# A change to a kernel

A Trainium2 kernel in raw Bass. Each change is traced through the code before it is run; then its result is given, and at the end why.

## The inputs

From the reference program:

~~~python
D_MODEL = 1024
BATCH = 1
SEQ = 1024
DEPTH = 1
CHUNK = 64
Q_BLOCK = 128
PLE_DIM = 256
D_FF = 4 * D_MODEL
EPS = 1e-6
GLA_HEADS = 4
GLA_DK = D_MODEL // 16
GLA_DV = D_MODEL // 8
GLA_GATE_RANK = 16
GLA_TAU = 16.0
GLA_WIDTH = GLA_HEADS * GLA_DV
MLA_HEADS = 8
MLA_NOPE = 64
MLA_ROPE = 32
MLA_V = 64
MLA_QK = MLA_NOPE + MLA_ROPE
MLA_Q_RANK = 256
MLA_KV_RANK = 128
MLA_WIDTH = MLA_HEADS * MLA_V
ROPE_THETA = 10000.0
D_MIX = GLA_WIDTH + MLA_WIDTH
IN_SPLITS = (GLA_HEADS * GLA_DK, GLA_HEADS * GLA_DK, GLA_WIDTH, GLA_GATE_RANK,
             GLA_WIDTH, MLA_Q_RANK, MLA_KV_RANK, MLA_ROPE)
D_IN = (GLA_HEADS * GLA_DK * 2 + GLA_WIDTH * 2 + GLA_GATE_RANK
        + MLA_Q_RANK + MLA_KV_RANK + MLA_ROPE)
POOL_WINDOWS = (2, 4, 8, 16)
N_POOL_GROUPS = len(POOL_WINDOWS)
POOL_WIDTH = D_MODEL // 2
POOL_GC = POOL_WIDTH // N_POOL_GROUPS
HEAD_DIM = 64
N_Q_HEADS = (D_MODEL // 2) // HEAD_DIM
N_KV_HEADS = 2
GROUP = N_Q_HEADS // N_KV_HEADS
WINDOW = 128
BLOCK = 128
def setup_inputs(seed=0):
    out = dict(first_inputs(seed))
    for name, value in second_inputs(seed + 1).items():
        if name != "x":
            out[name + "_2"] = value
    return out
def setup_inputs(seed=0):
    import zlib
    import numpy as np
    out = dict(_drawn_inputs(seed))
    spreads = {}
    factors = {'gla_gate_b': 2.89,
     'mla_q_norm': 6.879,
     'mla_kv_norm': 3.632,
     'qk_norm_q': 6.492,
     'qk_norm_k': 6.408,
     'ple_norm': 14.731,
     'b_ple_gate': 14.937,
     'b_in_2': 4.556,
     'attn_sinks_2': 8.0,
     'gla_gate_w2': 3.274,
     'gla_out_norm': 3.25}
    for name, (base, spread) in spreads.items():
        noise = np.random.default_rng([zlib.crc32(name.encode()), seed]).standard_normal(out[name].shape)
        drawn = base * np.exp(spread * noise) if base else spread * noise
        out[name] = __import__('jax').numpy.asarray(drawn.astype(out[name].dtype))
    for name, factor in factors.items():
        out[name] = (out[name] * factor).astype(out[name].dtype)
    return out
~~~

## The kernel

This version passes the check below. Parts that the changes do not touch are left out, as marked.

~~~python
import math
from contextlib import ExitStack
import concourse.bass as bass
import numpy as np
from concourse import mybir
F32 = mybir.dt.float32
F32R = mybir.dt.float32r
I32 = mybir.dt.int32
ACT = mybir.ActivationFunctionType
ALU = mybir.AluOpType
AX_X = mybir.AxisListType.X
P = 128
S = 1024
D = 1024
DT = D // P
HALF = 512
# ... lines 17 to 21 left out
MH, NOPE, ROPE, QKD = 8, 64, 32, 96
LEVELS = [32, 16, 8, 4, 2, 1]
PIECES = [(qt, c0, min((qt + 1) * P - c0, HALF)) for qt in range(WIN) for c0 in range(0, (qt + 1) * P, HALF)]
PIECES_T = [(half, kt, max(half * HALF, kt * P), (half + 1) * HALF - max(half * HALF, kt * P))
            for half in range(2) for kt in range(4 * half + 4)]
HD, NQ, NKV = 64, 8, 2
# ... lines 28 to 36 stand in the diff
def build(nc, t):
    ctx = ExitStack()
    with ctx:
        base = (nc.sbuf_base + 31) // 32 * 32
        nc.bump_sbuf(int(207.75 * 1024) + base - nc.sbuf_base)
        def at(name, shape, kb, dt=F32):
            return nc.alloc_sbuf_tensor_at(name, shape, dt, offset=base + int(kb * 1024))
        def sem(name):
            return ctx.enter_context(nc.semaphore(name))
        XB, PB, QB_, WB, TB, RB, CB = 0, 32, 96, 160, 184, 192, 204
        X = at("X", [P, DT, S], XB)
        opP_hi, opP_lo = at("opP_hi", [P, DT, S], PB, F32R), at("opP_lo", [P, DT, S], PB + 32, F32R)
        opQ_hi, opQ_lo = at("opQ_hi", [P, DT, S], QB_, F32R), at("opQ_lo", [P, DT, S], QB_ + 32, F32R)
        w_stage = at("w_stage", [P, 2, 1024], WB)
        w_hi, w_lo = at("w_hi", [P, 2, 1024], WB + 8, F32R), at("w_lo", [P, 2, 1024], WB + 16, F32R)
        T = at("T", [P, 2, S], TB)
        R = at("R", [P, S], RB)
        ssq = at("ssq", [P, S], RB + 4)
        sqs = at("sqs", [P, S], RB + 8)
        ones = at("ones", [P, P], CB)
        ident = at("ident", [P, P], CB + 0.5)
        col = at("col", [P, NCOL], CB + 1)
        small = at("small", [P, 64], CB + 1.5)
        eps_c, one_c, halfpi_c = small[:, 0:1], small[:, 1:2], small[:, 2:3]
# ... lines 61 to 63 left out
        Z = at("Z", [P, 16, S], QB_)
# ... lines 65 to 68 left out
        QE = [at("QE0", [P, 2, WIN, 2, CHUNK], QB_ + 40), at("QE1", [P, 2, WIN, 2, CHUNK], PB + 48)]
# ... lines 70 to 110 left out
        vb2 = at("vb2", [P, 2, 2, P], QB_ + 61)
        mask2 = at("mask2", [P, 2, 256], TB)
        qb2 = at("qb2", [P, 2, 4, P], RB + 8)
        wpool = at("wpool", [P, 4, P], RB + 4)
        icnt = at("icnt", [P, 4, 16], CB + 1.75)
# ... lines 116 to 121 stand in the diff
        w_landed = [sem("w_landed0"), sem("w_landed1")]
        w_hi_done, w_lo_done = sem("w_hi_done"), sem("w_lo_done")
        mm_done, evac_done = sem("mm_done"), sem("evac_done")
        operand_hi, operand_ready = sem("operand_hi"), sem("operand_ready")
        sq_done, ssq_done, stat_done, r_done = sem("sq_done"), sem("ssq_done"), sem("stat_done"), sem("r_done")
        x_landed = [sem(f"x_landed{k}") for k in range(DT)]
        x_back = [sem("x_back0"), sem("x_back1")]
        p_landed, cst_landed, ones_set = sem("p_landed"), sem("cst_landed"), sem("ones_set")
        pp_mm, pp_evac, pp_spilled = sem("pp_mm"), sem("pp_evac"), sem("pp_spilled")
        act_step, dve_step, pool_step = sem("act_step"), sem("dve_step"), sem("pool_step")
        relu_sq = sem("relu_sq")
        pp_back, gated, pp_used, x_upd = sem("pp_back"), sem("gated"), sem("pp_used"), sem("x_upd")
        y_stored = sem("y_stored")
        g = {n: sem("gla_" + n) for n in (
            "consts", "w2", "zero", "logit", "lin", "soft", "cum", "exps", "kdec", "ln", "tr", "trc", "upd", "states",
            "lexp", "lq", "lk", "lmm", "lcp", "out", "oraw", "sq", "nst", "rn", "sig", "gated", "normed", "fin")}
        m = {n: sem("mla_" + n) for n in (
            "w0", "w1", "wv", "misc", "consts", "stat", "r", "lat", "angle", "sin", "job", "jev", "sq", "rr", "nrm",
            "swap", "swn", "rope", "scores", "corner", "red", "mx", "st", "exp", "pv", "inv", "ofree", "krot", "ln")}
# ... lines 141 to 147 stand in the diff
            def __init__(self, eng, steps):
                self.eng, self.steps, self.n = eng, steps, 0
            def __call__(self, ins):
                ins.then_inc(self.steps, 1)
                self.n += 1
                self.eng.wait_ge(self.steps, self.n)
        def tile(ap, n):
            return ap[:, n, :] if isinstance(n, int) else ap[:, bass.ds(n, 1), :].rearrange("p a b -> p (a b)")
        def stream(eng, b0, n, body, n0=0, begun=0):
            with eng.Fori(begun, n // 2) as i:
                for j in range(2):
                    body(i * 2 + (b0 + j), i + b0 // 2, i * 2 + (n0 + j), j)
        def started(step):
            def body(b, turn, n, slot):
                return step(b, turn, n, slot, split_next=False)
            return body
        def normed(eng, b0, n, step, n0=0):
            started(step)(b0, b0 // 2, n0, 0)
            step(b0 + 1, b0 // 2, n0 + 1, 1)
            if n > 2:
                stream(eng, b0, n, step, n0, 1)
# ... lines 169 to 178 stand in the diff
            sp.wait_ge(evac_done, B_WOUT)
            def head_weights(h, slot):
                if not isinstance(h, int) or h >= 2:
                    sp.wait_ge(m["job"], h * 12 - 20)
                sp.dma_start(wq_h[:, slot, :], t["w_uq"][bass.ds(h * P, P), :]).then_inc(m[f"w{slot}"], 16)
                sp.dma_start(wk_h[:, slot, :], t["w_uk"][bass.ds(h * P, P), :]).then_inc(m[f"w{slot}"], 16)
            def swap(h, slot):
                sp.wait_ge(m["nrm"], h * 2 + 2)
                if not isinstance(h, int) or h >= 1:
                    sp.wait_ge(m["rope"], h)
                sp.dma_start(SW[64:80, :, :], QK[80:96, slot, :, :]).then_inc(m["swap"], 16)
                sp.dma_start(SW[80:96, :, :], QK[64:80, slot, :, :]).then_inc(m["swap"], 16)
# ... lines 191 to 199 left out
            sp.wait_ge(m["st"], 12 * MH + 1)
            def residual(k, turn, slot):
                if not isinstance(k, int):
                    sp.wait_ge(x_back[slot], turn * 16)
                sp.dma_start(tile(X, k), t["xT"][bass.ds(k * P, P), :]).then_inc(x_back[slot], 16)
            residual(0, 0, 0)
            residual(1, 0, 1)
            with sp.Fori(0, 3) as i:
# ... lines 208 to 218 stand in the diff
            pool.dma_start(col[:, :], t["cols"]).then_inc(cst_landed, 16)
            pool.dma_start(ident[:, :], t["ident"]).then_inc(cst_landed, 16)
            pool.dma_start(p_f[:, :, :], t["pT"].rearrange("(k p) n -> p k n", p=P)).then_inc(p_landed, 16)
            for k in range(DT):
                pool.dma_start(X[:, k, :], t["xT"][k * P:(k + 1) * P, :]).then_inc(x_landed[k], 16)
            pool.memset(ones[:, :], 1.0).then_inc(ones_set, 1)
            pool.memset(eps_c, EPS).then_inc(ones_set, 1)
# ... lines 226 to 229 left out
            pool.wait_ge(ssq_done, 9)
# ... lines 231 to 233 left out
            pool.wait_ge(stat_done, 1)
# ... lines 235 to 288 left out
            for sw, n in ((swq[:, :, :], 4), (swk[:, :].unsqueeze(1), 1)):
                pool.tensor_tensor(sw, sw, bc(tabS[:, :].unsqueeze(1), [P, n, S]), ALU.mult).then_inc(s["swn"], 1)
            pool.wait_ge(s["pool"], 4)
            pool.dma_start(mask2[:, :, :], t["mask2"]).then_inc(s["consts"], 16)
            pool.wait_ge(mm_done, B_WO2)
# ... lines 294 to 313 stand in the diff
            def w_high(b, turn, slot):
                act.wait_ge(w_landed[slot], turn * 16 + 16)
                if not isinstance(b, int) or b >= 2:
                    act.wait_ge(mm_done, b - 1)
                act.activation(w_hi[:, slot, :], w_stage[:, slot, :], ACT.Copy).then_inc(w_hi_done, 1)
            def settle(done=ones_set, value=4):
                act.wait_ge(done, value)
            def next_high(b, turn, slot):
                w_high(b + 1, turn + slot, 1 - slot)
            def square_free(norm, n):
                act.wait_ge(ssq_done, n + (9 * norm + 1))
            def square(src, norm, n, waited=False):
                if not waited:
                    square_free(norm, n)
                act.activation(sqs[:, :], src, ACT.Square).then_inc(sq_done, 1)
            def one(ap, n):
                return ap[:, n:n + 1] if isinstance(n, int) else ap[:, bass.ds(n, 1)]
            def high(hi, src, cbase, n):
                settle()
                act.activation(tile(hi, n), src, ACT.Copy, scale=one(col, n + cbase)).then_inc(operand_hi, 1)
            def inverse_root(norm, users_done):
                if users_done is not None:
                    act.wait_ge(evac_done, users_done)
                act.wait_ge(stat_done, norm + 1)
                link(act.activation(R[:, :], banks(4, 2), ACT.Ln, scale=1.0 / D, bias=eps_c))
                act.activation(R[:, :], R[:, :], ACT.Exp, scale=-0.5).then_inc(r_done, 1)
# ... lines 340 to 414 left out
            def evacuate(h, slot, j):
                bank, half = 6 + j % 2, slice(j % 2 * HALF, (j % 2 + 1) * HALF)
# ... lines 417 to 483 left out
            def mlp(b0, hi, count0, last_group_steps):
                def up(gi):
                    def body(b, turn, n, slot, split_next=True):
                        if split_next:
                            next_high(b, turn, slot)
                        act.wait_ge(relu_sq, gi * 8 + n + (count0 + 1))
                        settle()
                        act.activation(tile(hi, n), T[:, slot, :], ACT.Copy).then_inc(operand_hi, 1)
                    return body
# ... lines 493 to 505 left out
            def down1():
                def body(b, turn, n, slot):
                    next_high(b, turn, slot)
                    act.wait_ge(evac_done, b + 1)
                    square_free(2, n)
                    high(opQ_hi, tile(X, n), C_PLE, n)
                    square(tile(X, n), 2, n, True)
# ... lines 513 to 537 left out
            for gi in range(4):
                act.wait_ge(s["pmm"], gi + 1)
                act.activation(X[:, gi, :], banks(2 * (gi % 2), 2), ACT.Copy,
                               scale=col[:, C_POOLS + gi:C_POOLS + gi + 1]).then_inc(s["y"], 1)
# ... lines 542 to 604 left out
            def merged(i, first):
                for j in range(2):
                    for q in range(3):
# ... lines 608 to 612 left out
                        if q < 2:
                            act.wait_ge(evac_done, i * 6 + (B_MRG + o + 1))
                            settle()
                            act.activation(T[:, q, :], T[:, q, :], ACT.Sigmoid,
                                           bias=one(col, i * 2 + (C_BIN + 10 + 8 * q + j))).then_inc(s["sig"], 1)
            merged(0, True)
            with act.Fori(1, 4) as i:
                merged(i, False)
            for k in range(DT):
                act.wait_ge(s["mrg"], k + 2)
# ... lines 623 to 655 stand in the diff
            def w_low(b, turn, slot):
                v.wait_ge(w_hi_done, b + 1)
                v.tensor_tensor(w_lo[:, slot, :], w_stage[:, slot, :], w_hi[:, slot, :].bitcast(F32), ALU.subtract)\
                 .then_inc(w_lo_done, 1)
            def next_low(b, turn, slot):
                w_low(b + 1, turn, 1 - slot)
            def one(ap, n):
                return ap[:, n:n + 1] if isinstance(n, int) else ap[:, bass.ds(n, 1)]
            def low(hi, lo, src, count, n, cbase=None):
                v.wait_ge(operand_hi, n + (count + 1))
                h = tile(hi, n).bitcast(F32)
                if cbase is None:
                    ins = v.tensor_tensor(tile(lo, n), src, h, ALU.subtract)
                else:
                    ins = v.scalar_tensor_tensor(tile(lo, n), src, one(col, n + cbase), h, ALU.mult, ALU.subtract)
                ins.then_inc(operand_ready, 1)
            def add_square(norm, n):
                v.wait_ge(ssq_done, n + (9 * norm + 1))
                v.wait_ge(sq_done, n + (8 * norm + 1))
                v.tensor_tensor(ssq[:, :], ssq[:, :], sqs[:, :], ALU.add).then_inc(ssq_done, 1)
            def zero_squares(norm):
                if norm:
                    v.wait_ge(stat_done, norm)
                v.memset(ssq[:, :], 0.0).then_inc(ssq_done, 1)
# ... lines 680 to 755 left out
            def factors(lv):
# ... lines 757 to 764 left out
                for par in range(2):
                    r = slice(64 * par, 64 * par + 64)
                    dst = QE[lv % 2][r, :, :, par, :].rearrange("p a w t -> p (a w) t").rearrange("p x (n l) -> p x n l", l=size)
# ... lines 768 to 888 left out
                    v.tensor_tensor(gr, gr, o, ALU.mult).then_inc(g["fin"], 1)
# ... lines 890 to 944 left out
                def up(gi):
                    def body(b, turn, n, slot, split_next=True):
                        if split_next:
                            next_low(b, turn, slot)
                        v.wait_ge(mm_done, b + 1)
                        v.wait_ge(operand_hi, gi * 8 + n + (ready0 - 1))
                        tt = T[:, slot, :]
                        v.tensor_tensor(tt, banks(2 * slot, 2), R[:, :], ALU.mult).then_inc(evac_done, 1)
                        v.wait_ge(evac_done, b + 1)
                        v.scalar_tensor_tensor(tt, tt, 0.0, tt, ALU.max, ALU.mult).then_inc(relu_sq, 1)
                        v.wait_ge(relu_sq, gi * 8 + n + (count0 + 1))
                        v.wait_ge(operand_hi, gi * 8 + n + (ready0 + 1))
                        v.tensor_tensor(tile(lo, n), tt, tile(hi, n).bitcast(F32), ALU.subtract).then_inc(operand_ready, 1)
                    return body
# ... lines 959 to 974 left out
            def acc_down(b, turn, n, slot):
                next_low(b, turn, slot)
                v.wait_ge(mm_done, b + 1)
                v.tensor_tensor(tile(X, n), tile(X, n), banks(2 * slot, 2), ALU.add).then_inc(evac_done, 1)
            def first_down(b, turn, n, slot):
# ... lines 980 to 982 left out
            def down1():
                def body(b, turn, n, slot):
                    acc_down(b, turn, n, slot)
                    v.wait_ge(evac_done, b + 1)
                    low(opQ_hi, opQ_lo, tile(X, n), O_GATE, n, C_PLE)
                    add_square(2, n)
# ... lines 989 to 1015 left out
            def pooled(gi):
# ... lines 1017 to 1019 left out
                src, step, slot = u, 1, 0
                while step < width:
                    dst = T[:, slot, :]
# ... lines 1023 to 1025 left out
                    src, step, slot = dst, step * 2, 1 - slot
# ... lines 1027 to 1085 left out
            def merged(i, first):
                for j in range(2):
                    n = i * 2 + j
                    for q in range(2):
# ... lines 1090 to 1095 left out
                        v.wait_ge(mm_done, b + 1)
                        v.wait_ge(s["mrg"], n + 1)
                        v.tensor_tensor(T[:, q, :], banks(2 * (o % 2), 2), R[:, :], ALU.mult).then_inc(evac_done, 1)
# ... lines 1099 to 1101 left out
                    v.wait_ge(mm_done, b + 1)
                    v.wait_ge(s["sig"], n * 2 + 2)
                    v.tensor_tensor(T[:, 0, :], T[:, 0, :], banks(4, 2), ALU.mult).then_inc(s["ptmp"], 1)
                    v.tensor_tensor(T[:, 1, :], T[:, 1, :], banks(6, 2), ALU.mult).then_inc(s["ptmp"], 1)
                    v.wait_ge(s["ptmp"], n * 2 + 2)
                    v.sem_inc(evac_done, 1)
                    v.tensor_tensor(tile(X, n), T[:, 0, :], T[:, 1, :], ALU.add).then_inc(s["mrg"], 1)
            merged(0, True)
            with v.Fori(1, 4) as i:
                merged(i, False)
# ... lines 1112 to 1157 stand in the diff
                for x, k in enumerate(ks):
                    if ready is not None:
                        pe.wait_ge(operand_ready, ready(k))
                    wh = w_hi[:, wslot, wcols(k if by_tile else x)]
                    wl = w_lo[:, wslot, wcols(k if by_tile else x)]
                    for weight, operand in ((wh, hi), (wh, lo), (wl, hi)):
                        for half in range(2):
                            mm = pe.matmul(ps[:, psum + half, :], weight, operand[:, k, half * HALF:(half + 1) * HALF],
                                           start=(begin and x == 0 and weight is wh and operand is hi),
                                           stop=(end and x == len(ks) - 1 and weight is wl))
                return mm
            def wcols(x):
                return slice(x * P, (x + 1) * P)
            def dense(hi, lo, ready, ks=range(DT)):
                def body(b, turn, n, slot, split_next=True):
                    pe.wait_ge(w_lo_done, b + 1)
                    pe.wait_ge(evac_done, b - 1)
                    product(2 * slot, slot, wcols, hi, lo, ks, ready, True).then_inc(mm_done, 1)
                return body
            def statistic(norm):
                pe.wait_ge(ssq_done, 9 * norm + 9)
                if norm:
                    pe.wait_ge(r_done, norm)
                for half in range(2):
                    mm = pe.matmul(ps[:, 4 + half, :], ones[:, :], ssq[:, half * HALF:(half + 1) * HALF], start=True, stop=True)
                mm.then_inc(stat_done, 1)
# ... lines 1184 to 1254 left out
            def updates(pr):
                for c in range(NCH):
                    toks = slice(64 * (c % 2), 64 * (c % 2) + 64)
                    bank = 4 + 2 * (c % 2) + (c // 2) // 4
# ... lines 1259 to 1280 left out
            def outputs(h):
                pr, r = h // 2, slice(64 * (h % 2), 64 * (h % 2) + 64)
                for w in range(WIN):
                    dst = banks(2 * h, 2)[:, w * P:(w + 1) * P]
# ... lines 1285 to 1345 left out
            def scores_t(h, slot, more, u):
                half, kt, q0, width = PIECES_T[u]
# ... lines 1348 to 1356 left out
            def values(h, slot, u):
                half, kt, q0, width = PIECES_T[u]
# ... lines 1359 to 1392 left out
            def mlp(b0, norm, ahi, alo, a0, hhi, hlo, h0, first):
                up = dense(ahi, alo, lambda k: a0 + k + 1)
                def down(gi):
                    return dense(hhi, hlo, lambda k: gi * 8 + (h0 + k + 1))
                def run(gi, off, step):
                    with pe.Fori(0, 4) as i:
                        for j in range(2):
                            step(gi * 16 + i * 2 + (b0 + off + j), None, None, j)
                first(up)
                run(0, 8, down(0))
                with pe.Fori(1, 4) as gi:
                    run(gi, 0, up)
                    run(gi, 8, down(gi))
# ... lines 1406 to 1464 left out
            with pe.Fori(0, 4) as i:
                for j in range(2):
                    for q in range(2):
                        o = 3 * j + q
                        b = i * 6 + (B_MRG + o)
                        dense(opP_hi, opP_lo, None)(b, None, None, o % 2)
                    o = 3 * j + 2
                    b = i * 6 + (B_MRG + o)
                    pe.wait_ge(w_lo_done, b + 1)
                    pe.wait_ge(s["mrg"], i * 2 + (j + 1))
# ... lines 1475 to 1501 stand in the diff
    def blocks(w):
        k, n = w.shape
        return w.reshape(k // P, P, n // P, P).transpose(2, 1, 0, 3).reshape(n // P * P, k // P * P)
    w_in = f["w_in"][0]
    q, k, v, low, r, cq, ckv, kr = np.split(w_in, np.cumsum([256, 256, 512, 16, 512, 256, 128]), axis=1)
    z = np.zeros((D, 48), np.float32)
    misc = np.concatenate([low, z, kr, z[:, :32]], axis=1)
# ... lines 1509 to 1512 left out
    def mlp(up, down):
        u, out = blocks(up), []
        for gi in range(4):
            out += [u[gi * 1024:(gi + 1) * 1024], blocks(down[gi * 1024:(gi + 1) * 1024])]
        return out
# ... lines 1518 to 1525 left out
    stream = np.concatenate(
# ... lines 1527 to 1546 left out
    for lv, size in enumerate(LEVELS):
        tt = np.concatenate([np.arange(n * 2 * size + size, (n + 1) * 2 * size) for n in range(P // (2 * size))])
# ... lines 1549 to 1584 left out
~~~

## The check

Each version is built for the chip and then run in the instruction-level simulator with its race detector on. The run must end, and the outputs must be finite and agree with the reference within bounds. A version can fail by a data race, a semaphore race, a deadlock, NaN or inf, wrong values, a read of memory that it has not written, or a refusal by the build. The simulator fills memory that was never written with NaN and refuses most reads of bytes that still belong to an earlier tile.

## Change 1, to the kernel above

~~~diff
--- before.py
+++ after.py
@@ -28,9 +28,11 @@
 POOL_W = (2, 4, 8, 16)
 NEG = -1e30
 B_PP, B_WIN, B_WOUT, B_MLP1 = 0, 2, 18, 26
-B_GATE, B_WIN2, B_MRG, B_WO2, B_MLP2, B_END = 90, 98, 108, 132, 140, 204
-O_PP, O_WIN, O_WOUT, O_UP1, O_H1, O_GATE, O_WIN2, O_Y, O_WO2, O_UP2, O_H2 = (
-    0, 2, 10, 18, 26, 58, 66, 74, 82, 90, 98)
+B_GATE, B_WIN2, B_MRG, B_WO2 = 90, 98, 108, 132
+B_WO2B, B_UPA, B_UPB, B_DN0, B_G1, B_DNA, B_DNB, B_END = 140, 148, 156, 164, 172, 212, 220, 228
+STREAM_ROWS = ((26, 140, 0), (140, 156, 8), (156, 220, 16), (220, 228, 24))
+O_PP, O_WIN, O_WOUT, O_UP1, O_H1, O_GATE, O_WIN2, O_Y, O_WO2, O_H2 = (
+    0, 2, 10, 18, 26, 58, 66, 74, 82, 90)
 C_ATTN, C_MLP, C_PLE, C_BPLE, C_MIXPRE, C_MIXPOST, C_MLPPRE, C_MLPPOST = range(0, 64, 8)
 C_BIN, C_POOLS, C_GATEB, C_GOUT, C_QN, C_KVN, C_QKQ, C_QKK, C_SINK = 64, 90, 94, 96, 97, 99, 100, 101, 102
 NCOL = 110
@@ -116,6 +118,10 @@
         m8, e8, d8, r8 = (small[:, 48 + 0:56], small[:, 56:64], small[:, 8:16], small[:, 16:24])
         nm8 = small[:, 24:32]
         Xre = at("Xre", [P, DT, S], PB + 32)
+        mix_sum, mix_sq = at("mix_sum", [P, HALF], RB + 4), at("mix_sq", [P, HALF], RB + 6)
+        res_sum, res_sq = at("res_sum", [P, HALF], RB + 8), at("res_sq", [P, HALF], RB + 10)
+        mix_r = [T[:, 1, HALF:S], T[:, 0, HALF:S]]
+        end_r = [R[:, 0:HALF], R[:, HALF:S]]
         ps = ctx.enter_context(nc.psum_tensor("ps", [P, 8, HALF], F32))
         def banks(a, n):
             return ps[:, a:a + n, :].rearrange("p a b -> p (a b)")
@@ -141,7 +147,11 @@
         s = {n: sem("swa_" + n) for n in (
             "consts", "z", "pool", "ptmp", "pmm", "y", "vtr", "vtc", "zero", "swap", "rope", "swn", "blk", "vb", "qk", "sc", "mx",
             "exp", "den", "tra", "tca", "pv", "on", "otr", "otc", "spill", "sig", "mrg", "mt", "sqsum", "scaled")}
-        fin, normed_out, x2_spilled = [sem("fin0"), sem("fin1")], sem("normed_out"), sem("x2_spilled")
+        x2_spilled = sem("x2_spilled")
+        n4 = {n: sem("mix_" + n) for n in ("sq", "sum", "stat", "ln", "r", "scaled", "x2")}
+        n5 = {n: sem("res_" + n) for n in ("hi", "ready", "sq", "sum", "stat", "ln", "r")}
+        n6 = {n: sem("end_" + n) for n in ("sq", "sum", "stat", "ln", "r", "normed", "out")}
+        h0 = {n: sem("ffa_" + n) for n in ("relu", "hi", "ready")}
         def bc(ap, shape):
             return ap.to_broadcast(shape)
         class Link:
@@ -169,10 +179,11 @@
         block = ctx.enter_context(nc.Block())
         @block.sync
         def _(sp):
-            def load(b, turn, n, slot):
+            def load(b, turn, n, slot, rows_back=0):
                 if not (isinstance(b, int) and b < 2):
                     sp.wait_ge(w_lo_done, b - 1)
-                sp.dma_start(w_stage[:, slot, :], t["w_stream"][bass.ds(b * P, P), :]).then_inc(w_landed[slot], 16)
+                sp.dma_start(w_stage[:, slot, :], t["w_stream"][bass.ds(b * P - rows_back * P, P), :])\
+                  .then_inc(w_landed[slot], 16)
             load(0, 0, 0, 0)
             load(1, 0, 1, 1)
             stream(sp, 2, B_WOUT, load)
@@ -208,11 +219,12 @@
                 for j in range(2):
                     load(i * 2 + (B_WOUT + 2 + j), None, None, j)
                     residual(i * 2 + (2 + j), i + 1, j)
-            stream(sp, B_WOUT + 8, B_END - B_WOUT - 8, load)
+            for first, end, back in STREAM_ROWS:
+                stream(sp, first, end - first, lambda b, turn, n, slot: load(b, turn, n, slot, back))
             for k in range(DT):
-                sp.wait_ge(fin[k % 2], k // 2 + 1)
-                sp.dma_start(t["out"][k * P:(k + 1) * P, :], X[:, k, :]).then_inc(y_stored, 16)
-            sp.wait_ge(y_stored, 16 * DT)
+                sp.wait_ge(n6["out"], DT + k + 1)
+                sp.dma_start(t["out"][k * P:(k + 1) * P, HALF:S], X[:, k, HALF:S]).then_inc(y_stored, 16)
+            sp.wait_ge(y_stored, 16 * 2 * DT)
         @block.gpsimd
         def _(pool):
             link = Link(pool, pool_step)
@@ -294,20 +306,37 @@
             pool.wait_ge(s["spill"], 16)
             for k in range(DT):
                 pool.dma_start(Xre[:, k, :], t["x_spill"][k * P:(k + 1) * P, :]).then_inc(x_landed[k], 16)
-            for k in range(DT):
-                pool.wait_ge(s["scaled"], k + 1)
-                pool.wait_ge(x_landed[k], 32)
-                pool.tensor_tensor(X[:, k, :], X[:, k, :], Xre[:, k, :], ALU.add).then_inc(s["mt"], 1)
-            pool.wait_ge(s["mt"], DT)
-            pool.dma_start(t["x_spill"].rearrange("(k p) n -> p k n", p=P), X[:, :, :]).then_inc(x2_spilled, 16)
-            pool.wait_ge(x2_spilled, 16)
-            pool.wait_ge(mm_done, B_MLP2 + 56)
+            def residual_half(half):
+                c = slice(half * HALF, (half + 1) * HALF)
+                for k in range(DT):
+                    pool.wait_ge(n4["scaled"], half * DT + k + 1)
+                    pool.wait_ge(x_landed[k], 32)
+                    pool.tensor_tensor(X[:, k, c], X[:, k, c], Xre[:, k, c], ALU.add).then_inc(n4["x2"], 1)
+                    if k == 0:
+                        pool.sem_inc(n5["sum"], 1)
+                    if k >= 2:
+                        square_in(half, k - 1)
+                square_in(half, DT - 1)
+            def square_in(half, k):
+                pool.wait_ge(n5["sq"], half * DT + k + 1)
+                pool.wait_ge(n5["sum"], half * DT + k)
+                pool.tensor_tensor(res_sum[:, :], res_sum[:, :], res_sq[:, :], ALU.add).then_inc(n5["sum"], 1)
+            residual_half(0)
+            pool.wait_ge(n4["x2"], DT)
+            pool.dma_start(t["x_spill"].rearrange("(k p) n -> p k n", p=P)[:, :, 0:HALF], X[:, :, 0:HALF]).then_inc(x2_spilled, 16)
+            residual_half(1)
+            pool.wait_ge(n4["x2"], 2 * DT)
+            pool.dma_start(t["x_spill"].rearrange("(k p) n -> p k n", p=P)[:, :, HALF:S], X[:, :, HALF:S]).then_inc(x2_spilled, 16)
+            pool.wait_ge(x2_spilled, 32)
+            pool.wait_ge(mm_done, B_DNA)
             for k in range(DT):
                 pool.dma_start(Xre[:, k, :], t["x_spill"][k * P:(k + 1) * P, :]).then_inc(x_landed[k], 16)
-            for k in range(1, DT, 2):
-                pool.wait_ge(normed_out, k + 1)
+            for k in range(DT):
+                pool.wait_ge(n6["normed"], k + 1)
                 pool.wait_ge(x_landed[k], 48)
-                pool.tensor_tensor(X[:, k, :], X[:, k, :], Xre[:, k, :], ALU.add).then_inc(fin[1], 1)
+                pool.tensor_tensor(X[:, k, 0:HALF], X[:, k, 0:HALF], Xre[:, k, 0:HALF], ALU.add).then_inc(n6["out"], 1)
+                pool.wait_ge(n6["out"], k + 1)
+                pool.dma_start(t["out"][k * P:(k + 1) * P, 0:HALF], X[:, k, 0:HALF]).then_inc(y_stored, 16)
         @block.scalar
         def _(act):
             link = Link(act, act_step)
@@ -623,33 +652,94 @@
                 if k == 0:
                     act.wait_ge(mm_done, B_WO2)
                 act.activation(opQ_hi[:, k, :], X[:, k, :], ACT.Copy).then_inc(operand_hi, 1)
-            def wo2_step(b, turn, n, slot):
-                next_high(b, turn, slot)
-                act.wait_ge(evac_done, b + 1)
-                square(tile(X, n), 4, n)
-            act.wait_ge(operand_ready, O_UP2)
-            stream(act, B_WO2, 8, wo2_step)
-            next_high(B_MLP2, B_MLP2 // 2, 0)
-            inverse_root(4, B_MLP2)
-            for k in range(DT):
-                act.wait_ge(s["mt"], k + 1)
-                high(opP_hi, X[:, k, :], C_MLPPRE, k)
+            def half_root(norm, half, bank, dst):
+                act.wait_ge(norm["stat"], half + 1)
+                act.activation(dst, ps[:, bank, :], ACT.Ln, scale=1.0 / D, bias=eps_c).then_inc(norm["ln"], 1)
+                act.wait_ge(norm["ln"], half + 1)
+                act.activation(dst, dst, ACT.Exp, scale=-0.5).then_inc(norm["r"], 1)
+            def cols_of(half):
+                return slice(half * HALF, (half + 1) * HALF)
+            def mix_square(half, n):
+                if n >= 2:
+                    act.wait_ge(n4["sum"], half * DT + n)
+                elif half and n == 0:
+                    act.wait_ge(n4["stat"], 1)
+                act.activation((mix_sq if n else mix_sum)[:, :], X[:, n, cols_of(half)], ACT.Square).then_inc(n4["sq"], 1)
+            def res_high(half, k):
+                act.wait_ge(n4["x2"], half * DT + k + 1)
+                settle()
+                act.activation(opP_hi[:, k, cols_of(half)], X[:, k, cols_of(half)], ACT.Copy,
+                               scale=col[:, C_MLPPRE + k:C_MLPPRE + k + 1]).then_inc(n5["hi"], 1)
                 if k >= 2:
-                    act.wait_ge(s["sqsum"], k - 1)
-                act.activation((sqs if k % 2 == 0 else ssq)[:, :], X[:, k, :], ACT.Square).then_inc(sq_done, 1)
-            act.wait_ge(s["scaled"], DT)
-            inverse_root(5, B_MLP2)
-            def down2():
-                def body(b, turn, n, slot):
-                    next_high(b, turn, slot)
-                    act.wait_ge(evac_done, b + 1)
-                    square(tile(X, n), 6, n)
-                stream(act, B_MLP2 + 56, 6, body)
-                body(B_END - 2, B_END // 2 - 1, 6, 0)
-                act.wait_ge(evac_done, B_END)
-                square(X[:, 7, :], 6, 7)
-            mlp(B_MLP2, opQ_hi, 32, down2)
-            inverse_root(6, B_END)
+                    act.wait_ge(n5["sum"], half * DT + k)
+                elif half and k == 0:
+                    act.wait_ge(n5["stat"], 1)
+                act.activation((res_sq if k else res_sum)[:, :], X[:, k, cols_of(half)], ACT.Square).then_inc(n5["sq"], 1)
+            def ffa_high(half, n, slot):
+                act.wait_ge(h0["relu"], half * DT + n + 1)
+                settle()
+                act.activation(opQ_hi[:, n, cols_of(half)], T[:, slot, cols_of(half)], ACT.Copy).then_inc(h0["hi"], 1)
+            for n in range(DT):
+                next_high(B_WO2 + n, (B_WO2 + n) // 2, n % 2)
+                act.wait_ge(evac_done, B_WO2 + n + 1)
+                mix_square(0, n)
+            for n in range(DT):
+                next_high(B_WO2B + n, (B_WO2B + n) // 2, n % 2)
+                if n == 0:
+                    half_root(n4, 0, 4, mix_r[0])
+                act.wait_ge(evac_done, B_WO2B + n + 1)
+                mix_square(1, n)
+                if n:
+                    res_high(0, n - 1)
+            for n in range(DT):
+                next_high(B_UPA + n, (B_UPA + n) // 2, n % 2)
+                if n == 0:
+                    res_high(0, DT - 1)
+                    half_root(n4, 1, 5, mix_r[1])
+                    half_root(n5, 0, 6, end_r[0])
+                if n:
+                    res_high(1, n - 1)
+                ffa_high(0, n, n % 2)
+            for n in range(DT):
+                next_high(B_UPB + n, (B_UPB + n) // 2, n % 2)
+                if n == 0:
+                    res_high(1, DT - 1)
+                    half_root(n5, 1, 7, end_r[1])
+                ffa_high(1, n, n % 2)
+            def down_split(first):
+                stream(act, first, 8, lambda b, turn, n, slot: next_high(b, turn, slot))
+            def up_split(gi):
+                with act.Fori(0, 4) as i:
+                    for j in range(2):
+                        next_high(gi * 16 + i * 2 + (B_G1 - 16 + j), gi * 8 + i + (B_G1 - 16) // 2, j)
+                        act.wait_ge(relu_sq, gi * 8 + i * 2 + (j + 25))
+                        settle()
+                        act.activation(tile(opQ_hi, i * 2 + j), T[:, j, :], ACT.Copy).then_inc(operand_hi, 1)
+            down_split(B_DN0)
+            with act.Fori(1, 3) as gi:
+                up_split(gi)
+                with act.Fori(0, 4) as i:
+                    for j in range(2):
+                        next_high(gi * 16 + i * 2 + (B_G1 - 8 + j), gi * 8 + i + (B_G1 - 8) // 2, j)
+            up_split(3)
+            def end_square(half, n):
+                if n >= 2:
+                    act.wait_ge(n6["sum"], half * DT + n)
+                elif half and n == 0:
+                    act.wait_ge(n6["stat"], 1)
+                act.activation((mix_sq if n else mix_sum)[:, :], X[:, n, cols_of(half)], ACT.Square).then_inc(n6["sq"], 1)
+            for n in range(DT):
+                next_high(B_DNA + n, (B_DNA + n) // 2, n % 2)
+                act.wait_ge(evac_done, B_DNA + n + 1)
+                end_square(0, n)
+            for n in range(DT):
+                if n < DT - 1:
+                    next_high(B_DNB + n, (B_DNB + n) // 2, n % 2)
+                if n == 0:
+                    half_root(n6, 0, 4, end_r[0])
+                act.wait_ge(evac_done, B_DNB + n + 1)
+                end_square(1, n)
+            half_root(n6, 1, 5, end_r[1])
         @block.vector
         def _(v):
             link = Link(v, dve_step)
@@ -1112,46 +1202,121 @@
             v.wait_ge(s["mrg"], DT + 1)
             for k in range(DT):
                 low(opQ_hi, opQ_lo, X[:, k, :], O_WO2, k)
-            zero_squares(4)
-            def wo2_step(b, turn, n, slot):
-                next_low(b, turn, slot)
+            def cols_of(half):
+                return slice(half * HALF, (half + 1) * HALF)
+            def mix_in(b, half, n):
+                next_low(b, None, n % 2)
                 v.wait_ge(mm_done, b + 1)
-                v.tensor_copy(tile(X, n), banks(2 * slot, 2)).then_inc(evac_done, 1)
-                add_square(4, n)
-            stream(v, B_WO2, 8, wo2_step)
-            next_low(B_MLP2, None, 0)
-            v.wait_ge(r_done, 5)
-            v.wait_ge(evac_done, B_MLP2)
-            v.wait_ge(ssq_done, 45)
-            v.sem_inc(ssq_done, 9)
-            def scaled(k):
-                v.scalar_tensor_tensor(X[:, k, :], X[:, k, :], col[:, C_MIXPOST + k:C_MIXPOST + k + 1], R[:, :],
-                                       ALU.mult, ALU.mult).then_inc(s["scaled"], 1)
-            scaled(0)
-            scaled(1)
+                v.tensor_copy(X[:, n, cols_of(half)], ps[:, 2 * (n % 2) + half, :]).then_inc(evac_done, 1)
+                if n:
+                    v.wait_ge(n4["sq"], half * DT + n + 1)
+                    v.wait_ge(n4["sum"], half * DT + n)
+                    v.tensor_tensor(mix_sum[:, :], mix_sum[:, :], mix_sq[:, :], ALU.add).then_inc(n4["sum"], 1)
+                else:
+                    v.sem_inc(n4["sum"], 1)
+            def scale_mix(half, k):
+                if k == 0:
+                    v.wait_ge(n4["r"], half + 1)
+                v.wait_ge(evac_done, B_WO2 + half * DT + k + 1)
+                v.scalar_tensor_tensor(X[:, k, cols_of(half)], X[:, k, cols_of(half)],
+                                       col[:, C_MIXPOST + k:C_MIXPOST + k + 1], mix_r[half], ALU.mult, ALU.mult)\
+                 .then_inc(n4["scaled"], 1)
+            def res_low(half, k):
+                v.wait_ge(n5["hi"], half * DT + k + 1)
+                v.scalar_tensor_tensor(opP_lo[:, k, cols_of(half)], X[:, k, cols_of(half)],
+                                       col[:, C_MLPPRE + k:C_MLPPRE + k + 1],
+                                       opP_hi[:, k, cols_of(half)].bitcast(F32), ALU.mult, ALU.subtract)\
+                 .then_inc(n5["ready"], 1)
+            def ffa(b, half, n):
+                slot, c = n % 2, cols_of(half)
+                v.wait_ge(mm_done, b + 1)
+                if n >= 2:
+                    v.wait_ge(h0["hi"], half * DT + n - 1)
+                v.tensor_tensor(T[:, slot, c], ps[:, 2 * slot + half, :], end_r[half], ALU.mult).then_inc(evac_done, 1)
+                v.wait_ge(evac_done, b + 1)
+                v.scalar_tensor_tensor(T[:, slot, c], T[:, slot, c], 0.0, T[:, slot, c], ALU.max, ALU.mult)\
+                 .then_inc(h0["relu"], 1)
+                v.wait_ge(h0["hi"], half * DT + n + 1)
+                v.wait_ge(h0["relu"], half * DT + n + 1)
+                v.tensor_tensor(opQ_lo[:, n, c], T[:, slot, c], opQ_hi[:, n, c].bitcast(F32), ALU.subtract)\
+                 .then_inc(h0["ready"], 1)
+            for n in range(DT):
+                mix_in(B_WO2 + n, 0, n)
+            for n in range(DT):
+                mix_in(B_WO2B + n, 1, n)
+                scale_mix(0, n)
+                if n:
+                    res_low(0, n - 1)
+            for n in range(DT):
+                next_low(B_UPA + n, None, n % 2)
+                if n == 0:
+                    res_low(0, DT - 1)
+                    v.wait_ge(n5["r"], 1)
+                scale_mix(1, n)
+                ffa(B_UPA + n, 0, n)
+                if n:
+                    res_low(1, n - 1)
+            for n in range(DT):
+                next_low(B_UPB + n, None, n % 2)
+                if n == 0:
+                    res_low(1, DT - 1)
+                    v.wait_ge(n5["r"], 2)
+                ffa(B_UPB + n, 1, n)
+            v.wait_ge(x2_spilled, 32)
+            stream(v, B_DN0, 8, first_down)
+            def up_rest(gi):
+                with v.Fori(0, 4) as i:
+                    for j in range(2):
+                        b = gi * 16 + i * 2 + (B_G1 - 16 + j)
+                        tt, n = T[:, j, :], i * 2 + j
+                        next_low(b, None, j)
+                        v.wait_ge(mm_done, b + 1)
+                        v.wait_ge(operand_hi, gi * 8 + n + (O_H2 - 9))
+                        v.tensor_tensor(tt, banks(2 * j, 2), R[:, :], ALU.mult).then_inc(evac_done, 1)
+                        v.wait_ge(evac_done, b + 1)
+                        v.scalar_tensor_tensor(tt, tt, 0.0, tt, ALU.max, ALU.mult).then_inc(relu_sq, 1)
+                        v.wait_ge(relu_sq, gi * 8 + n + 25)
+                        v.wait_ge(operand_hi, gi * 8 + n + (O_H2 - 7))
+                        v.tensor_tensor(tile(opQ_lo, n), tt, tile(opQ_hi, n).bitcast(F32), ALU.subtract)\
+                         .then_inc(operand_ready, 1)
+            v.wait_ge(h0["hi"], 2 * DT)
+            with v.Fori(1, 3) as gi:
+                up_rest(gi)
+                with v.Fori(0, 4) as i:
+                    for j in range(2):
+                        acc_down(gi * 16 + i * 2 + (B_G1 - 8 + j), None, i * 2 + j, j)
+            up_rest(3)
+            def end_in(b, half, n):
+                if b < B_END - 1:
+                    next_low(b, None, n % 2)
+                v.wait_ge(mm_done, b + 1)
+                v.tensor_tensor(X[:, n, cols_of(half)], X[:, n, cols_of(half)], ps[:, 2 * (n % 2) + half, :], ALU.add)\
+                 .then_inc(evac_done, 1)
+                if n:
+                    v.wait_ge(n6["sq"], half * DT + n + 1)
+                    v.wait_ge(n6["sum"], half * DT + n)
+                    v.tensor_tensor(mix_sum[:, :], mix_sum[:, :], mix_sq[:, :], ALU.add).then_inc(n6["sum"], 1)
+                else:
+                    v.sem_inc(n6["sum"], 1)
+            def end_scale(half, k):
+                v.wait_ge(evac_done, B_DNA + half * DT + k + 1)
+                v.scalar_tensor_tensor(X[:, k, cols_of(half)], X[:, k, cols_of(half)],
+                                       col[:, C_MLPPOST + k:C_MLPPOST + k + 1], end_r[half], ALU.mult, ALU.mult)\
+                 .then_inc(n6["normed"], 1)
+            for n in range(DT):
+                end_in(B_DNA + n, 0, n)
+            for n in range(DT):
+                end_in(B_DNB + n, 1, n)
+                if n == 0:
+                    v.wait_ge(n6["r"], 1)
+                end_scale(0, n)
+            v.wait_ge(n6["r"], 2)
+            v.wait_ge(n6["out"], DT)
             for k in range(DT):
-                if k + 2 < DT:
-                    scaled(k + 2)
-                low(opP_hi, opP_lo, X[:, k, :], O_UP2, k, C_MLPPRE)
-            def down2():
-                def body(b, turn, n, slot):
-                    acc_down(b, turn, n, slot)
-                    add_square(6, n)
-                stream(v, B_MLP2 + 56, 6, body)
-                body(B_END - 2, B_END // 2 - 1, 6, 0)
-                v.wait_ge(mm_done, B_END)
-                v.tensor_tensor(X[:, 7, :], X[:, 7, :], banks(2, 2), ALU.add).then_inc(evac_done, 1)
-                add_square(6, 7)
-            mlp(B_MLP2, 5, opQ_hi, opQ_lo, 32, O_H2, None, down2)
-            v.wait_ge(r_done, 7)
-            v.wait_ge(evac_done, B_END)
-            for k in range(DT):
-                v.scalar_tensor_tensor(X[:, k, :], X[:, k, :], col[:, C_MLPPOST + k:C_MLPPOST + k + 1], R[:, :],
-                                       ALU.mult, ALU.mult).then_inc(normed_out, 1)
-                if k % 2 == 0:
-                    v.wait_ge(normed_out, k + 1)
-                    v.wait_ge(x_landed[k], 48)
-                    v.tensor_tensor(X[:, k, :], X[:, k, :], Xre[:, k, :], ALU.add).then_inc(fin[0], 1)
+                end_scale(1, k)
+                v.wait_ge(n6["normed"], DT + k + 1)
+                v.wait_ge(x_landed[k], 48)
+                v.tensor_tensor(X[:, k, HALF:S], X[:, k, HALF:S], Xre[:, k, HALF:S], ALU.add).then_inc(n6["out"], 1)
         @block.tensor
         def _(pe):
             def product(psum, wslot, wcols, hi, lo, ks, ready=None, by_tile=False, begin=True, end=True):
@@ -1475,27 +1640,59 @@
                     product(4, o % 2, wcols, opQ_hi, opQ_lo, range(4), lambda k: O_Y + k + 1)
                     product(6, o % 2, lambda x: wcols(x + 4), opQ_hi, opQ_lo, range(4, 8), lambda k: O_Y + k + 1)\
                         .then_inc(mm_done, 1)
-            stream(pe, B_WO2, 8, dense(opQ_hi, opQ_lo, lambda k: O_WO2 + k + 1))
-            statistic(4)
-            def first_up(up):
-                pe.wait_ge(w_lo_done, B_MLP2 + 1)
-                pe.wait_ge(evac_done, B_MLP2)
-                pe.wait_ge(r_done, 5)
+            def half_block(b, slot, half, hi, lo, ready=None, between=None):
+                c = slice(half * HALF, (half + 1) * HALF)
+                pe.wait_ge(w_lo_done, b + 1)
+                pe.wait_ge(evac_done, b - 1)
                 for k in range(DT):
-                    pe.wait_ge(sq_done, 8 * 5 + k + 1)
-                    for half in range(2):
-                        mm = pe.matmul(ps[:, 4 + half, :], ones[:, :],
-                                       (sqs if k % 2 == 0 else ssq)[:, half * HALF:(half + 1) * HALF],
-                                       start=(k == 0), stop=(k == DT - 1))
-                    mm.then_inc(s["sqsum"], 1)
-                    mm = product(0, 0, wcols, opP_hi, opP_lo, (k,), lambda k: O_UP2 + k + 1, True, k == 0, k == DT - 1)
-                pe.wait_ge(s["sqsum"], DT)
-                pe.sem_inc(stat_done, 1)
+                    if ready is not None:
+                        ready(k)
+                    for weight, operand in ((w_hi, hi), (w_hi, lo), (w_lo, hi)):
+                        mm = pe.matmul(ps[:, 2 * slot + half, :], weight[:, slot, wcols(k)], operand[:, k, c],
+                                       start=(k == 0 and weight is w_hi and operand is hi),
+                                       stop=(k == DT - 1 and weight is w_lo))
+                    if between is not None and k == 3:
+                        between()
                 mm.then_inc(mm_done, 1)
-                up(B_MLP2 + 1, None, None, 1)
-                stream(pe, B_MLP2, 8, up, 0, 1)
-            mlp(B_MLP2, 5, opP_hi, opP_lo, O_UP2, opQ_hi, opQ_lo, O_H2, first_up)
-            statistic(6)
+            def half_statistic(norm, half, bank, total):
+                pe.wait_ge(norm["sum"], half * DT + DT)
+                pe.matmul(ps[:, bank, :], ones[:, :], total[:, :], start=True, stop=True).then_inc(norm["stat"], 1)
+            for n in range(DT):
+                half_block(B_WO2 + n, n % 2, 0, opQ_hi, opQ_lo, lambda k: pe.wait_ge(operand_ready, O_WO2 + k + 1))
+            for n in range(DT):
+                half_block(B_WO2B + n, n % 2, 1, opQ_hi, opQ_lo,
+                           between=(lambda: half_statistic(n4, 0, 4, mix_sum)) if n == 0 else None)
+            for n in range(DT):
+                half_block(B_UPA + n, n % 2, 0, opP_hi, opP_lo, lambda k: pe.wait_ge(n5["ready"], k + 1),
+                           (lambda: half_statistic(n4, 1, 5, mix_sum)) if n == 0 else None)
+                if n == 0:
+                    half_statistic(n5, 0, 6, res_sum)
+            half_block(B_UPB, 0, 1, opP_hi, opP_lo, lambda k: pe.wait_ge(n5["ready"], DT + k + 1))
+            half_statistic(n5, 1, 7, res_sum)
+            for n in range(1, DT):
+                half_block(B_UPB + n, n % 2, 1, opP_hi, opP_lo)
+            up2 = dense(opP_hi, opP_lo, None)
+            def h_tiles(gi):
+                return dense(opQ_hi, opQ_lo, lambda k: gi * 8 + (O_H2 - 7 + k))
+            with pe.Fori(0, 4) as i:
+                for j in range(2):
+                    b = i * 2 + (B_DN0 + j)
+                    pe.wait_ge(h0["ready"], 2 * DT)
+                    dense(opQ_hi, opQ_lo, None)(b, None, None, j)
+            with pe.Fori(1, 3) as gi:
+                for off, step in ((0, up2), (8, h_tiles(gi))):
+                    with pe.Fori(0, 4) as i:
+                        for j in range(2):
+                            step(gi * 16 + i * 2 + (B_G1 - 16 + off + j), None, None, j)
+            with pe.Fori(0, 4) as i:
+                for j in range(2):
+                    up2(i * 2 + (B_G1 + 32 + j), None, None, j)
+            for n in range(DT):
+                half_block(B_DNA + n, n % 2, 0, opQ_hi, opQ_lo, lambda k: pe.wait_ge(operand_ready, O_H2 + 17 + k))
+            for n in range(DT):
+                half_block(B_DNB + n, n % 2, 1, opQ_hi, opQ_lo,
+                           between=(lambda: half_statistic(n6, 0, 4, mix_sum)) if n == 0 else None)
+            half_statistic(n6, 1, 5, mix_sum)
 def _layout(i):
     c = np.ascontiguousarray
     f = {k: np.asarray(v) for k, v in i.items()}
~~~

### Trace

1. Hunks in order.
- Constants: block indices, `STREAM_ROWS`, `O_H2` = 90.
- Buffers: `mix_sum`, `mix_sq`, `res_sum`, `res_sq` over `ssq`/`sqs`; `mix_r` in `T`; `end_r` in `R`.
- Semaphores `n4`, `n5`, `n6`, `h0`; `fin` and `normed_out` dropped.
- Sync: `load` with `rows_back`; output stores of the right half.
- Pool: residual and square sums by halves, two spills, left-half output.
- Scalar: squares, roots and highs by halves; mlp unrolled.
- Vector: `mix_in`, `scale_mix`, `res_low`, `ffa`, `up_rest`, `end_in`, `end_scale`.
- PE: `half_block`, `half_statistic` in banks 4 to 7.

2. Weight rows. WO2 is blocks 132..139, rows 132..139. 140..147 minus 8 gives 132..139 again. 148..155 minus 8 gives 140..147; 156..163 minus 16 gives the same. 164..171 gives 148..155; 172..219 gives 156..203, so DNA (212..219) reads 196..203, and DNB (220..227) minus 24 gives 196..203. Every half pass has the weights of its partner.

3. Weight turns. `next_high(132, 66, 0)` waits for `w_landed[1]` at 66*16+16, the 67th load of slot 1, block 133. In `up_split`, gi=1: block 172, turn 8+78 = 86, which is 172/2. The down loop begins at 16+164 = 180, turn 90. At DNB the last call is n=6, high for 227. Vector stops at `b < B_END - 1`. No block is skipped or doubled.

4. Space. `mix_sum` 196..198 KB, `mix_sq` 198..200, `res_sum` 200..202, `res_sq` 202..204; `CB` starts at 204. No overlap among them. `mix_r[0]` is `T[:,1,512:1024]`, `mix_r[1]` is `T[:,0,512:1024]`; UPA uses only columns 0..511 of `T`. UPB n=0 overwrites `T[:,0,512:]`, but Vector first waits `n5["r"]` 2, which rests on x2 16 and so on scaled 16. Semaphores: the listed ones come to about 150, under the 256 on the core, of which some are reserved.

5. Is `opP_lo` written while `Xre` (same bytes, PB+32) is still read? `res_low(half,k)` waits `n5["hi"]` half*8+k+1; Scalar's increment follows `n4["x2"]` half*8+k+1, posted by Pool's add that read `Xre[:,k,c]`. The halves touch disjoint columns. Xre's reload waits `mm_done` 212, after block 211, the last reader of `opP`. Closed.

6. Can `sem_inc` stand in for an addition? The Trainium skill's page on PSUM says a sequencer increment does not wait for earlier engine work. In `mix_in`, half 1, n=0, `v.sem_inc(n4["sum"], 1)` could take 7 to 8 ahead of the add of n=7. But it follows `mm_done` 141, and block 140 contains `half_statistic(n4, 0, 4, mix_sum)`, which waited for 8. The n6 sum has the same shape through block 220.

7. Pool's increment of `n5["sum"]` has no such block. At half 1, k=0 it follows `n4["scaled"]` 9. Vector's `scale_mix(1, 0)` comes after `v.wait_ge(n5["r"], 1)`, which requires n5 stat 1, hence sum 8 from `square_in(0, 7)`. So 8 is made of the right eight increments.

8. Sum buffers. Pool calls `square_in` with 1..6 in the loop, then 7: sums 2..8. Scalar at k>=2 waits half*8+k before overwriting `res_sq`, exactly the add of k-1. At half 1, k=0 it waits stat 1 before `res_sum`. `mix_square` follows the same counts: n=2 of half 1 waits 10.

9. Does the start of UPA cycle? PE block 148 needs ready 1..4, then n4 sum 16 (both from WO2B), then ready 8. Vector does `next_low(148)`, which needs w_hi 150, done first by Scalar's `next_high(148)` on mm_done 148. `res_low(0,7)` needs hi 8; Scalar's `res_high(0,7)` needs x2 8 and sum 7, both free of block 148. Scalar then takes n4 stat 2, then n5 stat 1 after the block; Pool's last square supplies the sum. Vector then gets `n5["r"]` 1, scales and evacuates. It advances.

10. Middle of UPA, n=3. Vector: `scale_mix(1,3)`, `ffa` waits h0 hi 4. Scalar first runs `res_high(1,2)`: x2 11 needs scaled 11 (given at n=2), and sum 10 needs `square_in(1,1)`, run after x2 11 with sq 10 available. Then `ffa_high(0,3)`. UPB n=0: `res_high(1,7)` gives hi 16, `res_low(1,7)` gives ready 16, block 156 runs, stat 2 and r 2 follow. No cycle.

11. PSUM. `half_block` uses bank 2*slot+half and waits evac b-1, so block b-2 is out. UPB writes banks 1 and 3; DN0's block 164 takes banks 0 and 1 with evac 163, covering block 162. Statistics use 4, 5, 6, 7, whose merged readers finished before WO2's squares. Block 220 with the statistic between its matmuls opens bank 4, not bank 1, so first-matmul clearing, bank-wide according to the Trainium skill's page on PSUM, spares the partial sum.

12. Operand reuse. `ffa_high(0,n)` writes `opQ_hi` after relu, after mm_done 149 or later, past block 147, the last WO2B reader. Group 1 overwrites `opQ` after mm_done 173, past DN0. T slots: `v.wait_ge(h0["hi"], 16)` comes before `up_rest(1)`.

13. Counts. relu_sq stands at 32; gi=1, n=0 waits 8+25 = 33. operand_hi stands at 90; the wait before T reuse is 8+n+81 = 89+n, the later one 91+n. PE's ready is 8+83+k = 91+k; for gi=3 it is 107+k, equal to `O_H2 + 17 + k`. All agree. The body of `first_down` is partly left out; its use is unchanged from the shown scheme.

14. X and the spills. The first spill reads columns 0..511 while Pool adds to 512..1023. Both DMAs share `x2_spilled`, but only the total 32 is awaited, by Vector before `first_down` and by Pool before the reload. The x_spill overwrite follows all eight `x_landed` 32 waits. Scalar's squares of X precede n5 r 2, so `first_down` cannot overtake them.

15. End. `end_scale(0,n)` follows n6 r 1, after all left squares. `end_r[0]` is rewritten after group 3's evacuations read `R`. Pool posts `n6["out"]` 1..8; Vector waits 8 before posting 9..16, so sync's waits 9..16 have one meaning. y_stored gets 8 + 8 stores, 256 in all, equal to `16 * 2 * DT`.

16. Removed waits. `act.wait_ge(operand_ready, O_UP2)` guarded the old start; now block 132 waits operand_ready for all eight k, and squares follow its evacuation. The r_done and ssq_done waits go with their buffers' old use. Pool's operands are all SBUF, legal for it.

17. The forecast is a pass. The riskiest new access is Pool's sequencer increment of `n5["sum"]` beside the last left-half add; `v.wait_ge(n5["r"], 1)` before `scale_mix(1, 0)` closes it. Remaining doubt lies in left-out lines.

Verdict before the run: it passes the check (chance of passing: 84 in 100).

### Result

The version failed with a semaphore race.

~~~text
SemaphoreRace: SP (I-447) increments semaphore 136:y_stored from 128 to 144 and is not ordered after Pool (I-11289)'s wait for it >= 128, which can be met by Pool (I-692) (incremented it to 16), Pool (I-697) (incremented it to 32), Pool (I-702) (incremented it to 48), Pool (I-707) (incremented it to 64), Pool (I-712) (incremented it to 80), Pool (I-717) (incremented it to 96), Pool (I-722) (incremented it to 112), Pool (I-727) (incremented it to 128) and also by Pool (I-697) (incremented it to 32), Pool (I-702) (incremented it to 48), Pool (I-707) (incremented it to 64), Pool (I-712) (incremented it to 80), Pool (I-717) (incremented it to 96), Pool (I-722) (incremented it to 112), Pool (I-727) (incremented it to 128) and this update: on hardware the wait may pass after either.
~~~

## Trying a fix

The message sets SP's increment of `y_stored` from 128 to 144 against a Pool wait for 128. No printed Pool line waits on `y_stored`; I-11289, numbered far after Pool's stores I-692 to I-727, is likely a closing wait for Pool's own DMAs, 8 * 16 = 128. The change set it off: Pool's left-half stores post to the semaphore that SP's right-half stores also use. Those are held by `n6["out"]` 9 to 16, which says that Pool's additions are done, not that its stores have landed. So SP's 16 can replace one of Pool's eight increments. The total of 256 is sound only for SP's last wait. Pool needs its own count; ordering SP's stores behind Pool's would serialise the halves. `x2_spilled` has one issuer, so needs no mending.

~~~diff
--- before.py
+++ after.py
@@ -138,5 +138,5 @@
         relu_sq = sem("relu_sq")
         pp_back, gated, pp_used, x_upd = sem("pp_back"), sem("gated"), sem("pp_used"), sem("x_upd")
-        y_stored = sem("y_stored")
+        y_stored, left_stored = sem("y_stored"), sem("left_stored")
         g = {n: sem("gla_" + n) for n in (
             "consts", "w2", "zero", "logit", "lin", "soft", "cum", "exps", "kdec", "ln", "tr", "trc", "upd", "states",
@@ -225,5 +225,6 @@
                 sp.wait_ge(n6["out"], DT + k + 1)
                 sp.dma_start(t["out"][k * P:(k + 1) * P, HALF:S], X[:, k, HALF:S]).then_inc(y_stored, 16)
-            sp.wait_ge(y_stored, 16 * 2 * DT)
+            sp.wait_ge(y_stored, 16 * DT)
+            sp.wait_ge(left_stored, 16 * DT)
         @block.gpsimd
         def _(pool):
@@ -337,5 +338,5 @@
                 pool.tensor_tensor(X[:, k, 0:HALF], X[:, k, 0:HALF], Xre[:, k, 0:HALF], ALU.add).then_inc(n6["out"], 1)
                 pool.wait_ge(n6["out"], k + 1)
-                pool.dma_start(t["out"][k * P:(k + 1) * P, 0:HALF], X[:, k, 0:HALF]).then_inc(y_stored, 16)
+                pool.dma_start(t["out"][k * P:(k + 1) * P, 0:HALF], X[:, k, 0:HALF]).then_inc(left_stored, 16)
         @block.scalar
         def _(act):
~~~

Only Pool posts `left_stored` and only SP posts `y_stored`, each eight times 16, so a wait for 128 on either can be met in one way. SP still waits for both halves before it ends. One more semaphore fits the roughly 150 counted in step 4, and no buffer moves. The remaining risk is a fault hidden by this one, such as wrong values; the reported race lies in the last stores, so most of the schedule has probably been run. Chance of passing: 88 in 100.

The patched version passed the check.

The run confirms that separate counts remove the reported race and that no second fault shows in the check; the patched version was not run on a chip. It does not show where Pool's unprinted wait comes from; that it is a closing wait for Pool's own DMAs remains only likely. The patch cures the fault: each count has one printed issuer, and a wait for 128 on it needs all eight of its increments. It costs one more semaphore and leaves the two store streams unordered. The try's reason for sparing `x2_spilled` was too short: one issuer does not order the completions of two DMAs, and what makes that count safe is that the printed waits ask for the full 32.

## Why change 1 failed

The race detector's rule on order decides the case: for a `wait_ge`, an increment that the wait did not count gives no semaphore race if ordered after the wait, or after the increments that the wait counted. SP's store was ordered after neither. The Trainium skill's DMA page warns likewise about DMAs in flight that share one semaphore. Before the change the printed stores on `y_stored` had one issuer, SP.

On a chip Pool's wait could pass early. SP's `sp.wait_ge(y_stored, 16 * 2 * DT)` still needs all 256, and nothing printed follows Pool's wait, so harm is unclear (not run).

The trace in hindsight. Step 15 went wrong. It counted "8 + 8 stores, 256 in all, equal to `16 * 2 * DT`" and treated a matching total as enough. It did not ask whether the two issuers' increments were ordered, or whether a partial value of the count could serve Pool.

The printed code shows `.then_inc(y_stored, 16)` under both `@block.sync` and `@block.gpsimd`. SP's gate `n6["out"]` at `DT + k + 1` is posted by Vector after `v.wait_ge(n6["out"], DT)`. That proves Pool's eight adds, and none of Pool's eight stores. Pool's wait itself is not printed, but the unordered sharing of a DMA semaphore is, and it deserved its own question. Step 17 was wrong in its forecast: it named Pool's increment of `n5["sum"]` as the riskiest access and left the remaining doubt to left-out lines, while the sharing of `y_stored` stood in the printed ones.

Step 14 did ask about two DMAs sharing `x2_spilled`. There one engine issues both, and only the full 32 is awaited in the printed lines. The message raises nothing against it, and the patched version keeps it.

To carry over. When a change moves part of a DMA stream to another issuing engine, check each wait on the completion semaphore: every increment that it does not count must be ordered after the wait or after the increments that it counts. One issuer alone does not make a wait for part of the count safe. A correct grand total at the last wait does not show that an engine's wait for its own share can be met only by its own transfers.
